# Encoder layer with adaptive modulation, differential and latent attention, feed-forward

A Trainium2 kernel in Tile, and a series of changes to it. Each change is traced through the code, then its result is given.

The kernel computes one encoder layer over 256 rows of width 2048, held as two row tiles of 128 partitions in `xt`. Large matrix products go through `block`, which loads weight rows by DMA into `raw` tiles, splits them into `hi` and `lo` parts and issues three matmuls per pair of operands into PSUM, after which `evac` moves the sums out. The attention part has eight differential heads, built from `qk` and `dv`, and eight latent heads, built from `kn`, `krz`, `qn` and `qr`; both use `softmax_rows`. Python generators emit the work, and `run` merges several of them by adding each yielded cost divided by a weight and always stepping the stream with the smallest total. Dependent accesses to a tile execute in the order in which the code emits them, and tiles of one tag share a fixed number of slots.

## The inputs

The reference program's inputs, by name, type and shape:

~~~text
x: float32 [1, 256, 2048]
c: float32 [1, 2048]
positions: int32 [1, 256]
w_ada: float32 [1, 2048, 12288]
b_ada: float32 [1, 12288]
g_norm_mix: float32 [1, 2048]
w_in: float32 [1, 2048, 3904]
lambda_q1: float32 [1, 64]
lambda_k1: float32 [1, 64]
lambda_q2: float32 [1, 64]
lambda_k2: float32 [1, 64]
g_diff_sub: float32 [1, 128]
g_q_a: float32 [1, 512]
w_q_b: float32 [1, 512, 1536]
g_kv_a: float32 [1, 256]
w_kv_b: float32 [1, 256, 2048]
w_out: float32 [1, 2048, 2048]
g_norm_ffn: float32 [1, 2048]
w_ff1: float32 [1, 2048, 8192]
w_ff2: float32 [1, 8192, 2048]
g_final: float32 [2048]
~~~

## The kernel

This version passes the check below. Parts that the changes do not touch are left out, as marked.

~~~python
from contextlib import ExitStack, nullcontext
import numpy as np
import concourse.bass as bass
import concourse.tile as tile
from concourse import mybir
from concourse.bass_isa import ReduceOp
from concourse.masks import make_identity
from concourse._compat import with_exitstack
F32 = mybir.dt.float32
F32R = mybir.dt.float32r
I32 = mybir.dt.int32
AF = mybir.ActivationFunctionType
ALU = mybir.AluOpType
AX = mybir.AxisListType
P = 128
D = 2048
S = 256
T = S // P
KT = D // P
H = 8
DH = 64
DV = 128
ROT = 16
RH = ROT // 2
QL = 512
KVL = 256
NOPE = 128
ROPE = 64
DFF = 8192
QK_COLS = 2 * H * DV
V_COLS = H * DV
LAT = QL + KVL + ROPE
IN_COLS = QK_COLS + V_COLS + LAT
EPS = 1e-6
LAMBDA_INIT = 0.8 - 0.6 * float(np.exp(-0.3 * 0))
GROUPS = ((0, 2), (2, 4), (6, 6), (12, 4))
AHEAD = (1.17, 1.17, 2.632, 1.088, 1.17, 1.17)
RAW_BUFS = 5
EXTRA = ("x0", "x1", "gate")
W_BUFS = 4
ROT_AT = 2
GATE_PE = (False, True)
EARLY_PE = (False, False)
LATE_PE = (False, False)
NSPLIT = 4
FIN_ACT = (1, 3)
LAG = 2
LATE_K = 6
HEAD = 3
TAIL = (3, 2)
LW = 6.4
NA_ = (0, 2, 5, 18, 4, 2, 0)
PRI_ADA = 0
RW = (11.9, 5.6, 0.5, 2.88, 1.44, 28.56, 13.6, 6.8, 336.0, 45.0, 42.0, 3.53, 60.48, 6.0)
FW = (42.0, 2.0, 2, 2)
PRI_ATT = 0
TWO_PI = 2.0 * np.pi
INV_2PI = float(np.float32(1.0 / TWO_PI))
RND = 12582912.0
PI_LO = float(np.nextafter(np.float32(np.pi), np.float32(0)))
HALF_PI_HI = float(np.float32(np.pi / 2))
HALF_PI_LO = float(np.float32(np.pi / 2 - HALF_PI_HI))
def _pieces():
    out, rest = [], TWO_PI
    for _ in range(3):
        m, e = np.frexp(rest)
        piece = float(np.ldexp(np.floor(m * 256.0) / 256.0, e))
        out.append(piece)
        rest -= piece
    out.append(float(np.float32(rest)))
    return out
PIECES = _pieces()
@with_exitstack
def encoder_layer(ctx: ExitStack, tc: tile.TileContext, x, c, positions, w_ada, b_ada, g_norm_mix, w_in,
# ... lines 75 to 78 left out
    XQ, BQ = sy, sy
    def kview(w):
        return w.rearrange("(kt p) n -> p kt n", p=P)
    w_ada_v, w_in_v, w_q_v, w_kv_v = kview(w_ada), kview(w_in), kview(w_q_b), kview(w_kv_b)
    w_out_v, w_ff1_v, w_ff2_v = kview(w_out), kview(w_ff1), kview(w_ff2)
    const = ctx.enter_context(tc.tile_pool(name="const", bufs=1))
    wp = ctx.enter_context(tc.tile_pool(name="wp", bufs=1))
    act = ctx.enter_context(tc.tile_pool(name="act", bufs=1))
    small = ctx.enter_context(tc.tile_pool(name="small", bufs=4))
    psum = ctx.enter_context(tc.tile_pool(name="psum", bufs=4, space=bass.MemoryType.PSUM))
    banks = {"mm": 4, "at": 3, "gv": 1}
    def bank(name, tag="at"):
        return psum.tile([P, 512], F32, tag=tag, name=name, bufs=banks[tag])
    ring = {"n": 0, "extra": ()}
    def raw_tile(shape, name):
        if ring["extra"]:
            ring["n"] += 1
            i = ring["n"] % (RAW_BUFS + len(ring["extra"]))
            if i >= RAW_BUFS:
                return act.tile(shape, F32, tag=ring["extra"][i - RAW_BUFS], name=name)
        return wp.tile(shape, F32, tag="raw", name=name, bufs=RAW_BUFS)
    def split(shape, src, name):
        hi = wp.tile(shape, F32R, tag="hi", name=name + "_hi", bufs=W_BUFS)
        lo = wp.tile(shape, F32R, tag="lo", name=name + "_lo", bufs=W_BUFS)
        s.copy(hi, src)
        v.tensor_tensor(lo, src, hi.bitcast(F32), ALU.subtract)
        return hi, lo
    def splits(w, raw, name, ext):
        if not ext:
            return [split([P, w], raw[:, i, :], f"{name}{i}") for i in range(2)]
        hi = act.tile([P, 2, w], F32R, tag="n0", name=name + "_hi")
        lo = act.tile([P, 2, w], F32R, tag="n1", name=name + "_lo")
        for i in range(2):
            s.copy(hi[:, i, :], raw[:, i, :])
            v.tensor_tensor(lo[:, i, :], raw[:, i, :], hi[:, i, :].bitcast(F32), ALU.subtract)
        return [(hi[:, i, :], lo[:, i, :]) for i in range(2)]
    def rstd_of(ss, n, name, eps=EPS):
        w = ss.shape[-1]
        ms = small.tile([P, w], F32, tag=f"ms{w}", name=name + "_ms")
        v.tensor_scalar(ms, ss, 1.0 / n, eps, op0=ALU.mult, op1=ALU.add)
        r = small.tile([P, w], F32, tag=f"rs{w}", name=name + "_rs")
        g.tensor_tensor(r, ms, mhalf[:, 0:w], ALU.pow)
        return r
    def rstd_sum(ssp, n, name):
        ms = small.tile([P, 1], F32, tag="ms1", name=name + "_ms")
        junk = small.tile([P, 4], F32, tag="ssj", name=name + "_sj")
        s.activation(junk, ssp, AF.Identity, bias=eps4, scale=1.0 / n, accum_out=ms)
        r = small.tile([P, 1], F32, tag="rs1", name=name + "_rs")
        g.tensor_tensor(r, ms, mhalf[:, 0:1], ALU.pow)
        return r
    def run(*streams):
        todo = [[0.0, i, w, it] for i, (w, it) in enumerate(streams)]
        while todo:
            todo.sort(key=lambda e: (e[0], e[1]))
            e = todo[0]
            try:
                e[0] += next(e[3]) / e[2]
            except StopIteration:
                todo.pop(0)
    def prio(off, it):
        it = iter(it)
        while True:
            with tc.high_priority(offset=off) if off else nullcontext():
                r = next(it, None)
            if r is None:
                return
            yield r
    def chain(*its):
        for it in its:
            yield from it
    ident = const.tile([P, P], F32, name="ident")
    make_identity(nc, ident)
    ones = const.tile([P, 1], F32, name="ones")
    g.memset(ones, 1.0)
    mhalf = const.tile([P, 16], F32, name="mhalf")
    g.memset(mhalf, -0.5)
    eps4 = const.tile([P, 1], F32, name="eps4")
    g.memset(eps4, EPS / 4)
    def load_x(name, q=sy):
        tiles = [act.tile([P, D], F32, tag=f"x{t}", name=f"{name}{t}") for t in range(T)]
        for t in range(T):
            q.dma_start(tiles[t], x[t * P:(t + 1) * P, :])
        return tiles
    cols = const.tile([P, P], F32, name="cols")
    cs = const.tile([P, KT], F32, name="cs")
    bs1 = const.tile([P, KT], F32, name="bs1")
    gsub = const.tile([P, 1], F32, name="gsub")
    nlam = const.tile([P, 1], F32, name="nlam")
    NA = S + T * RH
    trig = const.tile([P, 2, NA], F32, name="trig")
    cosT, sinT = trig[:, 0, 0:S], trig[:, 1, 0:S]
    mf = const.tile([P, 2, KT], F32, name="mf")
    col = {}
    def ccol(nm, i=0, n=1):
        return cols[:, col[nm] + i:col[nm] + i + n]
    mix_stack = ctx.enter_context(ExitStack())
    proj_pool = mix_stack.enter_context(tc.tile_pool(name="proj", bufs=1))
    qk = [proj_pool.tile([P, QK_COLS], F32, tag=f"qk{t}", name=f"qk{t}") for t in range(T)]
    dv = [proj_pool.tile([P, V_COLS], F32, tag=f"dv{t}", name=f"dv{t}") for t in range(T)]
    lat = [proj_pool.tile([P, LAT], F32, tag=f"lat{t}", name=f"lat{t}") for t in range(T)]
    p1_stack = ctx.enter_context(ExitStack())
    p1 = p1_stack.enter_context(tc.tile_pool(name="p1", bufs=1))
    xt = load_x("x_in")
    def stage_cols(name, srcs, base):
        stage = p1.tile([P, P], F32, name=name)
        rows = 0
        for nm, src, n in srcs:
            (s if base == 0 else sy).dma_start(stage[rows:rows + n, :], src.rearrange("(r p) -> r p", p=P))
            for k, (sub, off) in nm.items():
                col[k] = base + rows + off
            rows += n
        pst = bank(name + "_ps")
        pe.transpose(pst[:, 0:rows], stage[0:rows, :], ident[0:rows, 0:rows])
        v.tensor_copy(cols[:, base:base + rows], pst[:, 0:rows])
    stage_cols("stage_a", (({"c": (16, 0)}, c, 16), ({"b_shift": (16, 0), "b_scale": (16, 16)}, b_ada[0:2 * D], 32),
                           ({"g_mix": (16, 0)}, g_norm_mix, 16)), 0)
    cexp = small.tile([P, KT], F32, tag="cexp", name="cexp", bufs=1)
# ... lines 196 to 200 left out
    cpad = const.tile([P, KT, 32], F32, name="cpad")
# ... lines 202 to 204 left out
    def rotary_and_lambda():
# ... lines 206 to 208 left out
        with tc.tile_pool(name="ang", bufs=1) as ap:
            cst = ap.tile([P, 16], F32, name="cst")
            sy.dma_start(cst, consts)
            posi = ap.tile([P, S + T], I32, name="posi")
            sy.dma_start(posi[:, 0:S], positions.partition_broadcast(P))
            sy.dma_start(posi[:, S:S + T], positions.rearrange("(t p) -> p t", p=P))
            lamv = ap.tile([P, 4, DH], F32, name="lamv")
            for i, src in enumerate((lq1, lk1, lq2, lk2)):
                sy.dma_start(lamv[:, i, :], src.partition_broadcast(P))
            lprod = ap.tile([P, 2, DH], F32, name="lprod")
            v.tensor_tensor(lprod[:, 0, :], lamv[:, 0, :], lamv[:, 1, :], ALU.mult)
            v.tensor_tensor(lprod[:, 1, :], lamv[:, 2, :], lamv[:, 3, :], ALU.mult)
            lsum = ap.tile([P, 2], F32, name="lsum")
# ... lines 222 to 225 left out
            posf = ap.tile([P, S + T], F32, name="posf")
            v.tensor_copy(posf, posi)
            ang = ap.tile([P, NA], F32, name="ang")
# ... lines 229 to 232 left out
            kk = ap.tile([P, NA], F32, name="kk")
# ... lines 234 to 244 left out
    def block(w_view, k0, nk, c0, w, lhs_hi, lhs_lo, name, evac, lk0=None, tail=1, rot=0, head=1, mid=None):
        lk0 = k0 if lk0 is None else lk0
        nh = [(0, w // 2), (w // 2, w - w // 2)]
        ps, held = None, []
        for k in range(0, nk, 2):
            raw = raw_tile([P, 2, w], f"{name}_r{k}")
            kr = k0 + (k + rot) % nk
            sy.dma_start(raw, w_view[:, kr:kr + 2, c0:c0 + w])
            held += [(k + i, *hl) for i, hl in enumerate(splits(w, raw, f"{name}_w{k}", len(held) >= W_BUFS))]
            if ps is None:
                ps = [[bank(f"{name}_p{t}{j}", "mm") for j in range(2)] for t in range(T)]
            last = k + 2 >= nk
            if not last and (k + 2 + 2 * tail > nk or k + 2 < 2 * head):
                yield 0.0
                continue
            outer = last or k + 2 == 2 * head > 2
            order = [(t, e) for t in range(T) for e in held] if outer else [(t, e) for e in held for t in range(T)]
            steps = [(t, e, li, j) for t, e in order for li in range(3) for j in range(2)]
            if last and mid:
                steps = steps[:len(steps) // 2] + [(T - 1, e, li, j) for j in range(2) for e in held for li in range(3)]
            for n_, (t, (kk, hi, lo), li, j) in enumerate(steps):
                if last and mid and n_ == len(steps) // 2:
                    for jj, (n0, nw) in enumerate(nh):
                        evac(0, jj, n0, nw, ps[0][jj][:, 0:nw])
                    mid()
                n0, nw = nh[j]
                lhs, rhs = ((lhs_hi, hi), (lhs_hi, lo), (lhs_lo, hi))[li]
                pe.matmul(ps[t][j][:, 0:nw], lhsT=lhs[(lk0 + kk) // 8][:, (lk0 + kk) % 8, t * P:(t + 1) * P],
                          rhs=rhs[:, n0:n0 + nw], start=(kk == 0 and li == 0), stop=(kk == nk - 1 and li == 2))
            if last:
                for t in range(1 if mid else 0, T):
                    for j, (n0, nw) in enumerate(nh):
                        evac(t, j, n0, nw, ps[t][j][:, 0:nw])
            yield 2.6 * len(held) * w / 1024
            held = []
    def ada_cols(which, k0, nk, name, hold):
# ... lines 281 to 292 left out
        ev = small.tile([P, 512], F32, tag="tmp", name=name + "_ev", bufs=2)
        s.copy(ev[:, 0:w], pg[:, 0:w])
        hold.append(ev)
    def ada_group(gi):
        k0, nk = GROUPS[gi]
        while nk > 0:
            n = min(nk, 4)
            yield from ada_part(k0, n)
            k0, nk = k0 + n, nk - n
    def ada_part(k0, nk):
# ... lines 303 to 311 left out
        md = small.tile([P, 16], F32, tag="md", name=f"md{gi}", bufs=2)
# ... lines 313 to 324 left out
    def ada_acc(which, half, name, done, late):
        acc = act.tile([P, 1024], F32, tag="adah", name=f"{name}{half}", bufs=2)
# ... lines 327 to 338 left out
    def ada_pe(which, name, done, qts=range(4)):
        for qt in qts:
            acc = small.tile([P, 512], F32, tag="tmp", name=f"{name}{qt}", bufs=2)
# ... lines 342 to 355 left out
    def ada_gate(which, gate, name, late, on_pe=(False, False)):
        def done(acc, half):
            for j in range(2):
                g.partition_all_reduce(gate[:, half * 1024 + j * 512:half * 1024 + (j + 1) * 512],
                                       acc[:, j * 512:(j + 1) * 512], P, ReduceOp.add)
        for half in range(2):
            if on_pe[half]:
                yield from ada_pe(which, name, lambda acc, qt: g.partition_all_reduce(
                    gate[:, qt * 512:(qt + 1) * 512], acc, P, ReduceOp.add), range(2 * half, 2 * half + 2))
            else:
                yield from ada_acc(which, half, name, done, late)
    def mod_cols(acc, w, row, c0, name):
        pcf = bank(name + "_pc")
        n = w // P
        for k in range(n):
            pe.matmul(pcf[:, k:k + 1], lhsT=acc[:, k * P:(k + 1) * P], rhs=ones[:, 0:1], start=True, stop=True)
        dst = mf[:, row, c0:c0 + n]
        if row == 0:
            v.tensor_scalar(dst, pcf[:, 0:n], 1.0, None, op0=ALU.add)
            v.tensor_tensor(dst, dst, ccol("g_ffn", c0, n), ALU.mult)
        else:
            v.tensor_copy(dst, pcf[:, 0:n])
    def ada_ffn(which, row, half, name, late, on_pe):
        if on_pe:
            yield from ada_pe(which, name, lambda acc, qt: mod_cols(acc, 512, row, qt * 4, f"{name}{qt}"),
                              range(2 * half, 2 * half + 2))
        else:
            yield from ada_acc(which, half, name, lambda acc, hf: mod_cols(acc, 1024, row, hf * 8, f"{name}{hf}"), late)
    def pair(name, halves, dt=F32R):
        return [[act.tile([P, 8, S], dt, tag=f"h{hf}{part}", name=f"{name}{hf}{part}") for hf in halves]
                for part in range(2)]
    hT_hi, hT_lo = pair("hT", (0, 1))
    xnT = [act.tile([P, 8, S], F32, tag=f"n{hf}", name=f"xnT{hf}") for hf in range(2)]
    for t in range(T):
        ss = small.tile([P, 1], F32, tag="ss", name=f"ss{t}")
# ... lines 391 to 393 left out
    for kp in range(0, KT, 2):
# ... lines 395 to 401 left out
        else:
            s.copy(dst, pt.rearrange("p (k q) -> p k q", k=2))
    def in_block(gi, part):
        k0, nk = GROUPS[gi]
        c0, w, dst, d0 = ((QK_COLS + V_COLS, LAT, lat, 0), (2048, 1024, dv, 0), (0, 1024, qk, 0),
                          (1024, 1024, qk, 1024))[part]
        def evac(t, j, n0, nw, ps):
            dd = dst[t][:, d0 + n0:d0 + n0 + nw]
            if gi == 0:
                s.copy(dd, ps)
            else:
                v.tensor_tensor(dd, ps, dd, ALU.add)
        return block(w_in_v, k0, nk, c0, w, hT_hi, hT_lo, f"in{gi}_{c0}", evac)
    NG = len(GROUPS)
    ring["extra"] = EXTRA
    run((1.0, ada_group(0)))
    for gi in range(NG - 1):
        k0, nk = GROUPS[gi]
        na = 2 * GROUPS[gi + 1][1]
        run((10.3 * nk, chain(*[in_block(gi, p_) for p_ in range(4)])), (na * AHEAD[gi], ada_group(gi + 1)))
        if gi == NG - 2:
            ring["extra"] = ()
        if gi == ROT_AT:
            rotary_and_lambda()
    p1_stack.close()
    at_stack = mix_stack
    at = at_stack.enter_context(tc.tile_pool(name="at", bufs=1))
    nq = QL // P
    nkv = KVL // P
    cq_hi, cq_lo = (act.tile([P, 8, S], F32R, tag=f"n{i}", name=f"cq{i}") for i in range(2))
    rw = [c_[:, nq + nkv:, :].rearrange("p x q -> p (x q)").rearrange("p (k a b) -> p k a b", k=nq, a=2)
          for c_ in (cq_hi, cq_lo)]
    mla_f = act.tile([P, D], F32, tag="x0", name="mla_f")
    kn = [mla_f[:, i * 512:(i + 1) * 512].rearrange("p (h q) -> p h q", h=2) for i in range(2)]
    vm = [mla_f[:, 1024 + i * 512:1024 + (i + 1) * 512].rearrange("p (t h e) -> p t h e", t=T, h=2) for i in range(2)]
    mla_g = act.tile([P, D], F32, tag="x1", name="mla_g")
# ... lines 438 to 440 left out
    qn_ring = [mla_g[:, 1024 + i * 512:1024 + (i + 1) * 512].rearrange("p (a q) -> p a q", a=2) for i in range(2)]
    for i in range(4):
        g.tensor_copy(swap[:, i * 32:(i + 1) * 32], ident[:, (i ^ 1) * 32:(i ^ 1) * 32 + 32])
    def rope_T(pt, name):
        t1 = small.tile([P, S], F32, tag="r1", name=name + "_r1", bufs=2)
        t2 = small.tile([P, S], F32, tag="r2", name=name + "_r2", bufs=1)
        v.tensor_tensor(t1, pt[:, 0:S], cosT, ALU.mult)
        v.tensor_tensor(t2, pt[:, S:2 * S], sinT, ALU.mult)
        return t1, t2
    def latent_prep():
        g.memset(krz, 0.0)
        kpd = []
        for t in range(T):
            for nm, o, n in (("q", 0, QL), ("kv", QL, KVL)):
                junk = small.tile([P, QL], F32, tag="tmp", name=f"junk{nm}{t}", bufs=2)
                ss = small.tile([P, 1], F32, tag="ss", name=f"ss{nm}{t}")
                s.activation(junk[:, 0:n], lat[t][:, o:o + n], AF.Square, accum_out=ss)
                r = rstd_of(ss, n, f"l{nm}{t}")
                v.tensor_scalar(lat[t][:, o:o + n], lat[t][:, o:o + n], r, None, op0=ALU.mult)
            kp_ = lat[t][:, QL + KVL:LAT]
            kd = at.tile([P, 4, DH], F32, tag="dqT", name=f"kpd{t}", bufs=2)
            g.tensor_copy(kd[:, 0:2, :], kp_.unsqueeze(1).broadcast_to((P, 2, DH)))
            g.tensor_copy(kd[:, 2:4, 0:32], kp_[:, 32:64].unsqueeze(1).broadcast_to((P, 2, 32)))
            g.tensor_copy(kd[:, 2:4, 32:64], kp_[:, 0:32].unsqueeze(1).broadcast_to((P, 2, 32)))
            kpd.append(kd)
        for kp in range(0, nq + nkv, 2):
            pt = bank(f"lT{kp}")
            for i in range(2):
                for t in range(T):
                    pe.transpose(pt[:, i * S + t * P:i * S + (t + 1) * P], lat[t][:, (kp + i) * P:(kp + i + 1) * P],
                                 ident)
            for i in range(2):
                k = kp + i
                gc = ccol("g_q", k) if k < nq else ccol("g_kv", k - nq)
                s.activation(cq_hi[:, k, :], pt[:, i * S:(i + 1) * S], AF.Copy, scale=gc)
                v.scalar_tensor_tensor(cq_lo[:, k, :], pt[:, i * S:(i + 1) * S], gc, cq_hi[:, k, :].bitcast(F32),
                                       op0=ALU.mult, op1=ALU.subtract)
            yield 0.5
        pt = bank("krT")
        for o in range(2):
            for t in range(T):
                pe.transpose(pt[:, o * S + t * P:o * S + (t + 1) * P],
                             kpd[t][:, 2 * o:2 * o + 2, :].rearrange("p a b -> p (a b)"), ident)
        t1, t2 = rope_T(pt, "kr")
        v.tensor_tensor(krz[0:64, 0, :], t1[0:64, :], t2[0:64, :], ALU.add)
        v.tensor_tensor(krz[64:128, 1, :], t1[64:128, :], t2[64:128, :], ALU.add)
        yield 0.5
    def three(ps, pairs):
        m = len(pairs) * 3
        i = 0
        for (ah, al), (bh, bl) in pairs:
            for a_, b_ in ((ah, bh), (ah, bl), (al, bh)):
                pe.matmul(ps, lhsT=a_, rhs=b_, start=(i == 0), stop=(i == m - 1))
                i += 1
    def latent_kv(hp):
        raw = raw_tile([P, nkv, 512], f"kv_r{hp}")
        sy.dma_start(raw, w_kv_v[:, :, hp * 512:(hp + 1) * 512])
        hi, lo = split([P, nkv, 2, 256], raw.rearrange("p k (h e) -> p k h e", h=2), f"kv{hp}")
        pk = bank(f"pk{hp}")
        for i in range(2):
            three(pk[:, i * S:(i + 1) * S],
                  [((hi[:, k, i, 0:P], lo[:, k, i, 0:P]), (cq_hi[:, nq + k, :], cq_lo[:, nq + k, :]))
                   for k in range(nkv)])
        s.copy(kn[hp % 2], pk.rearrange("p (h q) -> p h q", h=2))
        yield 1.3
        pv = bank(f"pv{hp}")
        for t in range(T):
            tl = slice(t * P, (t + 1) * P)
            three(pv[:, t * S:(t + 1) * S], [((cq_hi[:, nq + k, tl], cq_lo[:, nq + k, tl]),
                                              (hi[:, k, :, P:2 * P], lo[:, k, :, P:2 * P])) for k in range(nkv)])
        s.copy(vm[hp % 2], pv.rearrange("p (t h e) -> p t h e", t=T, h=2))
        yield 1.3
    def latent_q(hp, hold):
        raw = raw_tile([P, nq, 384], f"q_r{hp}")
        sy.dma_start(raw, w_q_v[:, :, hp * 384:(hp + 1) * 384])
        qs = [split([P, 2, 2, 192], raw[:, 2 * i:2 * i + 2, :].rearrange("p k (h e) -> p k h e", h=2),
                    f"q{hp}_{i}") for i in range(2)]
        for part in range(2):
            for i in range(2):
                s.copy(rw[part][:, 2 * i:2 * i + 2], qs[i][part].bitcast(F32)[:, :, :, NOPE:192])
        qn = qn_ring[hp % 2]
        pq = bank(f"pq{hp}")
        for i in range(2):
            three(pq[:, i * S:(i + 1) * S],
                  [((qs[k // 2][0][:, k % 2, i, 0:P], qs[k // 2][1][:, k % 2, i, 0:P]), (cq_hi[:, k, :], cq_lo[:, k, :]))
                   for k in range(nq)])
            yield 1.3
        s.copy(qn, pq.rearrange("p (h q) -> p h q", h=2))
        pr_ = bank(f"pr{hp}")
        three(pr_[:, 0:S], [([rw[part][:, k].rearrange("p a b -> p (a b)") for part in range(2)],
                             (cq_hi[:, k, :], cq_lo[:, k, :])) for k in range(nq)])
        s.copy(qx, pr_[:, 0:S])
        pe.matmul(pr_[:, S:2 * S], lhsT=swap, rhs=qx, start=True, stop=True)
        yield 1.8
        qr = at.tile([P, S], F32, tag="qr", name=f"qr{hp}", bufs=1)
        t1, t2 = rope_T(pr_, f"qr{hp}")
        v.tensor_tensor(qr, t1, t2, ALU.add)
        hold.append((qn, qr))
    def softmax_rows(sc, scale, p, sums, name):
        nm = small.tile([P, 2], F32, tag="nm", name=name + "_nm")
        v.tensor_reduce(nm, sc, AX.X, ALU.max, negate=True)
        v.tensor_scalar(nm, nm, scale, None, op0=ALU.mult)
        for i in range(2):
            s.activation(p[:, i, :], sc[:, i, :], AF.Exp, bias=nm[:, i:i + 1], scale=scale,
                         accum_out=sums[:, i:i + 1])
        v.reciprocal(sums, sums)
    def latent_scores(h, qn, qr):
        i = h % 2
        kh = kn[h // 2 % 2][:, i, :]
        sc = bank(f"ms{h}", "mm")
        for t in range(T):
            pe.matmul(sc[:, t * S:(t + 1) * S], lhsT=qn[:, i, t * P:(t + 1) * P], rhs=kh, start=True, stop=False)
            pe.matmul(sc[:, t * S:(t + 1) * S], lhsT=qr[:, t * P:(t + 1) * P], rhs=krz[:, i, :],
                      start=False, stop=True)
        p = p_buf()
        sums = small.tile([P, 2], F32, tag="sums", name=f"msum{h}")
        softmax_rows(sc.rearrange("p (t k) -> p t k", t=2), float((NOPE + ROPE) ** -0.5), p, sums, f"m{h}")
        for t in range(T):
            s.mul(p[:, t, :], p[:, t, :], sums[:, t:t + 1])
        return p
    def latent_probs_T(h, p):
        tp = bank(f"mtp{h}")
        for kt in range(T):
            for t in range(T):
                pe.transpose(tp[:, kt * S + t * P:kt * S + (t + 1) * P], p[:, t, kt * P:(kt + 1) * P], ident)
        pT = pT_buf()
        s.copy(pT, tp.rearrange("p (k q) -> p k q", k=2))
        return pT
    def latent_out(h, pT):
        po = bank(f"mo{h}")
        for kt in range(T):
            pe.matmul(po[:, 0:S], lhsT=vm[h // 2 % 2][:, kt, h % 2, :], rhs=pT[:, kt, :],
                      start=(kt == 0), stop=(kt == T - 1))
        s.copy(om_hi[0][:, h, :], po[:, 0:S])
        v.tensor_tensor(om_lo[0][:, h, :], po[:, 0:S], om_hi[0][:, h, :].bitcast(F32), ALU.subtract)
    def diff_rope(part):
        for t in range(T):
            gv = qk[t][:, part * 1024:(part + 1) * 1024].rearrange("p (g e) -> p g e", e=DH)
            ng = 2 * H
            x1, x2 = gv[:, :, 0:RH], gv[:, :, RH:ROT]
            cb = trig[:, 0, S + t * RH:S + (t + 1) * RH].unsqueeze(1).broadcast_to((P, ng, RH))
            sb = trig[:, 1, S + t * RH:S + (t + 1) * RH].unsqueeze(1).broadcast_to((P, ng, RH))
            t1 = small.tile([P, ng, RH], F32, tag="r1", name=f"d1{part}{t}", bufs=2)
            t2 = small.tile([P, ng, RH], F32, tag="r2", name=f"d2{part}{t}", bufs=1)
            v.tensor_tensor(t1, x1, sb, ALU.mult)
            v.tensor_tensor(t2, x2, sb, ALU.mult)
            v.tensor_tensor(x1, x1, cb, ALU.mult)
            v.tensor_tensor(x2, x2, cb, ALU.mult)
            v.tensor_tensor(x1, x1, t2, ALU.subtract)
            v.tensor_tensor(x2, x2, t1, ALU.add)
            yield 0.1
    def diff_heads_T(h):
        pt = bank(f"dT{h}")
        for o in range(2):
            for t in range(T):
                pe.transpose(pt[:, o * S + t * P:o * S + (t + 1) * P],
                             qk[t][:, o * 1024 + h * P:o * 1024 + (h + 1) * P], ident)
        qT = at.tile([P, S], F32, tag="dqT", name=f"dqT{h}", bufs=2)
        s.copy(qT, pt[:, 0:S])
        z = kz[h % 2]
        s.copy(z[0:64, 0, :], pt[0:64, S:2 * S])
        v.tensor_copy(z[64:128, 1, :], pt[64:128, S:2 * S])
        return qT, z
    def diff_scores(h, qT, z):
        ps = []
        for t in range(T):
            sc = bank(f"ds{h}{t}", "mm")
            pe.matmul(sc, lhsT=qT[:, t * P:(t + 1) * P], rhs=z.rearrange("p a b -> p (a b)"), start=True, stop=True)
            p = p_buf()
            sums = small.tile([P, 2], F32, tag="sums", name=f"dsum{h}{t}")
            softmax_rows(sc.rearrange("p (t k) -> p t k", t=2), float(DH ** -0.5), p, sums, f"d{h}{t}")
            v.tensor_tensor(sums[:, 1:2], sums[:, 1:2], nlam, ALU.mult)
            s.mul(p[:, 0, :], p[:, 0, :], sums[:, 0:1])
            v.scalar_tensor_tensor(p[:, 0, :], p[:, 1, :], sums[:, 1:2], p[:, 0, :], op0=ALU.mult, op1=ALU.add)
            ps.append(p)
        return ps
    def diff_probs_T(h, ps):
        tp = bank(f"dtp{h}")
        pT = pT_buf()
        for t in range(T):
            for kt in range(T):
                pe.transpose(tp[:, kt * S + t * P:kt * S + (t + 1) * P], ps[t][:, 0, kt * P:(kt + 1) * P], ident)
        s.copy(pT, tp.rearrange("p (k q) -> p k q", k=2))
        return pT
    def diff_out(h, pT):
        po = bank(f"do{h}")
        for t in range(T):
            for kt in range(T):
                pe.matmul(po[:, t * P:(t + 1) * P], lhsT=pT[:, kt, t * P:(t + 1) * P],
                          rhs=dv[kt][:, h * P:(h + 1) * P], start=(kt == 0), stop=(kt == T - 1))
        for t in range(T):
            s.mul(qk[t][:, h * P:(h + 1) * P], po[:, t * P:(t + 1) * P], 2.0 ** -32)
    def diff_norm():
        for t in range(T):
            o_ = qk[t][:, 0:1024]
            sq = qk[t][:, 1024:2048]
            o3 = o_.rearrange("p (h e) -> p h e", e=P)
            v.tensor_scalar(o_, o_, 2.0 ** 60, -(2.0 ** 60), op0=ALU.min, op1=ALU.max)
            s.activation(sq, o_, AF.Square)
            ss = small.tile([P, H], F32, tag="ss8", name=f"dss{t}")
            v.tensor_reduce(ss, sq.rearrange("p (h e) -> p h e", e=P), AX.X, ALU.add)
            r = rstd_of(ss, DV, f"dr{t}", eps=EPS * 2.0 ** -64)
            fin = small.tile([P, H], F32, tag="fin8", name=f"fin{t}")
            v.tensor_scalar(fin, ss, 2.0 ** 64, None, op0=ALU.is_lt)
            v.tensor_tensor(r, r, fin, ALU.mult)
            v.tensor_tensor(o3, o3, r.unsqueeze(2).broadcast_to((P, H, P)), ALU.mult)
            yield 0.1
        for hp in range(H // 2):
            pt = bank(f"oT{hp}")
            for i in range(2):
                for t in range(T):
                    h = 2 * hp + i
                    pe.transpose(pt[:, i * S + t * P:i * S + (t + 1) * P], qk[t][:, h * P:(h + 1) * P], ident)
            p3 = pt.rearrange("p (h q) -> p h q", h=2)
            hs = slice(2 * hp, 2 * hp + 2)
            s.activation(od_hi[0][:, hs, :], p3, AF.Copy, scale=gsub)
            v.scalar_tensor_tensor(od_lo[0][:, hs, :], p3, gsub, od_hi[0][:, hs, :].bitcast(F32),
                                   op0=ALU.mult, op1=ALU.subtract)
            yield 0.5
    def row_sums(name):
        return [small.tile([P, 4], F32, tag="ssp", name=f"{name}{t}", bufs=4) for t in range(T)]
    def mixer_out(n0, lhs, sums, mid=None):
        def evac(t, j, o, w, ps):
            sl = slice(n0 + o, n0 + o + w)
            tmp = small.tile([P, 512], F32, tag="tmp", name=f"mix{n0}{t}{j}", bufs=2)
            v.tensor_tensor(tmp, ps, gate_m[:, sl], ALU.mult)
            v.tensor_tensor(xt[t][:, sl], xt[t][:, sl], tmp, ALU.add)
            q = (n0 + o) // 512
            s.activation(tmp, xt[t][:, sl], AF.Square, accum_out=sums[t][:, q:q + 1])
        yield from block(w_out_v, 0, KT, n0, 1024, *lhs, f"out{n0}", evac, tail=TAIL[0] if n0 else 1, rot=H, mid=mid)
    gate_m = act.tile([P, D], F32, tag="gate", name="gate_m")
    late = []
    def flush():
        if late:
            late.pop()()
        yield 0.0
    def ada_rows(half, on_pe):
        yield from ada_ffn(4, 0, half, "scale_f", late, on_pe[0])
        yield from ada_ffn(3, 1, half, "shift_f", late, on_pe[1])
    ada_m = chain(ada_gate(2, gate_m, "gate_m", late, GATE_PE), flush(), ada_rows(0, EARLY_PE))
    ada_l = ada_rows(1, LATE_PE)
    ada_m = prio(PRI_ADA, ada_m)
    def take(it, n):
        for _ in range(n):
            r = next(it, None)
            if r is None:
                return
            yield r
# ... lines 689 to 695 left out
    asc = [act.tile([P, D], F32, tag=f"h1{i}", name=f"asc{i}") for i in range(2)]
    p_ring = [asc[i // 4][:, i % 4 * 512:(i % 4 + 1) * 512].rearrange("p (a q) -> p a q", a=2) for i in range(6)]
    if LAG > 1:
        p_ring += [lat[t][:, 0:512].rearrange("p (a q) -> p a q", a=2) for t in range(T)]
        p_ring.append(at.tile([P, 2, S], F32, tag="px", name="px"))
    kz = [asc[1][:, 1024 + i * 512:1024 + (i + 1) * 512].rearrange("p (a q) -> p a q", a=2) for i in range(2)]
    cnt = {"p": 0, "pT": 0}
    def p_buf():
        cnt["p"] += 1
        return p_ring[cnt["p"] % len(p_ring)]
    def pT_buf():
        cnt["pT"] += 1
        return at.tile([P, 2, S], F32, tag="pT", name=f"pT{cnt['pT']}", bufs=2)
# ... lines 709 to 740 left out
    def mod(dst, src, k):
        if k % 2 == 0:
            v.tensor_scalar(dst, src, mf[:, 0, k:k + 1], mf[:, 1, k:k + 1], op0=ALU.mult, op1=ALU.add)
        else:
            s.activation(dst, src, AF.Identity, bias=mf[:, 1, k:k + 1], scale=mf[:, 0, k:k + 1])
    rs, h2_hi, h2_lo = {}, [], []
    def h2_first(t):
# ... lines 748 to 756 left out
        xs = proj_pool.tile([P, 1024], F32, tag=f"qk{t}", name=f"xs{t}")
        tl = slice(t * P, (t + 1) * P)
        for q in range(2):
            sl = slice(q * 512, (q + 1) * 512)
            if q == 0:
                v.tensor_scalar(xs[:, sl], xt[t][:, sl], rs[t], None, op0=ALU.mult)
            else:
                s.mul(xs[:, sl], xt[t][:, sl], rs[t])
        for q in range(2):
            pt = bank(f"h2a{t}{q}")
            tmp = small.tile([P, 512], F32, tag="tmp", name=f"h2a{t}{q}t", bufs=2)
# ... lines 768 to 773 left out
            hq = h2_hi[0][:, 4 * q:4 * q + 4, tl]
            s.copy(hq, t3)
            v.tensor_tensor(h2_lo[0][:, 4 * q:4 * q + 4, tl], t3, hq.bitcast(F32), ALU.subtract)
    run((42.0, chain(out0, mixer_out(1024, mix_lhs, x1_sums, mid=lambda: h2_first(0)))),
        (RW[13], chain(ada_m, take(ada_l, 1), flush(), take(ada_l, NA_[5]))))
    h2_first(1)
    mix_stack.close()
# ... lines 781 to 783 left out
    ff = ctx.enter_context(tc.tile_pool(name="ff", bufs=1))
    acc = [ff.tile([P, D], F32, name=f"acc{t}") for t in range(T)]
    def h2_second():
        for t in range(T):
            for q in (2, 3):
                sl = slice(q * 512, (q + 1) * 512)
                if t == 0:
                    v.tensor_scalar(acc[t][:, sl], xt[t][:, sl], rs[t], None, op0=ALU.mult)
                else:
                    s.mul(acc[t][:, sl], xt[t][:, sl], rs[t])
        for k in range(8, 16):
            pt = bank(f"h2T{k}")
            for t in range(T):
                pe.transpose(pt[:, t * P:(t + 1) * P], acc[t][:, k * P:(k + 1) * P], ident)
            tmp = small.tile([P, S], F32, tag="r1", name=f"h2t{k}", bufs=2)
            mod(tmp, pt[:, 0:S], k)
            s.copy(h2_hi[1][:, k - 8, :], tmp)
            v.tensor_tensor(h2_lo[1][:, k - 8, :], tmp, h2_hi[1][:, k - 8, :].bitcast(F32), ALU.subtract)
    FC = 1024
    NCH = DFF // FC
    gate_f = None
    if NSPLIT < 4:
        gate_f = act.tile([P, D], F32, tag="gate", name="gate_f")
    parts = [ff.tile([P, T, FC], F32, tag=("rl", "gfin", "part")[i], name=f"part{i}") if i < 3 else
             act.tile([P, T, FC], F32, tag="gate", name=f"part{i}") for i in range(NSPLIT)]
    ada_f = None if gate_f is None else chain(ada_gate(5, gate_f, "gate_f", late), flush())
    def ff1_first(ci):
        def evac(t, j, o, w, ps):
            s.copy(parts[ci][:, t, o:o + w], ps)
        yield from block(w_ff1_v, 0, 8, ci * FC, FC, h2_hi, h2_lo, f"f1a_{ci}", evac,
                         head=HEAD if ci == 0 else 1)
    def ff1(ci, hold):
        split_k = ci < NSPLIT
        rl = parts[0] if ci == 0 and split_k else ff.tile([P, T, FC], F32, tag="rl", name=f"rl{ci}")
        def evac(t, j, o, w, ps):
            dst = rl[:, t, o:o + w]
            if split_k:
                part = parts[ci][:, t, o:o + w]
                v.tensor_tensor(part, ps, part, ALU.add)
                s.activation(dst, part, AF.Relu)
            else:
                s.activation(dst, ps, AF.Relu)
            v.tensor_tensor(dst, dst, dst, ALU.mult)
        k0 = 8 if split_k else 0
        yield from block(w_ff1_v, k0, KT - k0, ci * FC, FC, h2_hi, h2_lo, f"f1_{ci}", evac)
        hold.append(rl)
    def ff_T(ci, rl):
        f_hi = act.tile([P, FC // P, S], F32R, tag="n0", name=f"fh{ci}")
        f_lo = act.tile([P, FC // P, S], F32R, tag="n1", name=f"fl{ci}")
        for kp in range(0, FC // P, 2):
            pt = bank(f"fT{ci}_{kp}")
            for i in range(2):
                for t in range(T):
                    pe.transpose(pt[:, i * S + t * P:i * S + (t + 1) * P], rl[:, t, (kp + i) * P:(kp + i + 1) * P], ident)
            p3 = pt.rearrange("p (k q) -> p k q", k=2)
            s.copy(f_hi[:, kp:kp + 2, :], p3)
            v.tensor_tensor(f_lo[:, kp:kp + 2, :], p3, f_hi[:, kp:kp + 2, :].bitcast(F32), ALU.subtract)
        return [f_hi], [f_lo]
    def ff2(ci, f_hi, f_lo, last):
        nks = FC // P
        def evac_for(n0):
            def evac(t, j, o, w, ps):
                sl = slice(n0 + o, n0 + o + w)
                if ci == 0:
                    s.copy(acc[t][:, sl], ps)
                elif not last:
                    v.tensor_tensor(acc[t][:, sl], ps, acc[t][:, sl], ALU.add)
                    if ci == NCH - 2:
                        v.tensor_tensor(acc[t][:, sl], acc[t][:, sl], gate_f[:, sl], ALU.mult)
                        v.tensor_tensor(xt[t][:, sl], xt[t][:, sl], acc[t][:, sl], ALU.add)
                else:
                    q = (n0 + o) // 512
                    v.tensor_tensor(acc[t][:, sl], ps, gate_f[:, sl], ALU.mult)
                    v.tensor_tensor(xt[t][:, sl], xt[t][:, sl], acc[t][:, sl], ALU.add)
                    junk = small.tile([P, 512], F32, tag="tmp", name=f"sq{n0}{t}{j}", bufs=2)
                    s.activation(junk, xt[t][:, sl], AF.Square, accum_out=x2_sums[t][:, q:q + 1])
                    if n0 == 0:
                        v.tensor_tensor(acc[t][:, sl], xt[t][:, sl], gfin[:, sl], ALU.mult)
                    if q == 3:
                        finish(t)
            return evac
        for n0 in (0, 1024):
            yield from block(w_ff2_v, ci * nks, nks, n0, 1024, f_hi, f_lo, f"f2_{ci}_{n0}", evac_for(n0), lk0=0,
                             tail=TAIL[1] if last and n0 else 1)
    x2_sums = row_sums("x2s")
    def finish(t):
        r = rstd_sum(x2_sums[t], D, f"fin{t}")
        for q in (2, 3):
            sl = slice(q * 512, (q + 1) * 512)
            v.tensor_tensor(acc[t][:, sl], xt[t][:, sl], gfin[:, sl], ALU.mult)
        for q in range(4):
            sl = slice(q * 512, (q + 1) * 512)
            if q in FIN_ACT:
                s.mul(acc[t][:, sl], acc[t][:, sl], r)
            else:
                v.tensor_scalar(acc[t][:, sl], acc[t][:, sl], r, None, op0=ALU.mult)
            if q % 2 == 1:
                so = slice((q - 1) * 512, (q + 1) * 512)
                sy.dma_start(out[t * P:(t + 1) * P, so], acc[t][:, so])
    run((42.0, chain(*[ff1_first(ci) for ci in range(NSPLIT)])), (LW, ada_l))
    if late:
        run((1.0, flush()))
    h2_second()
    pend = None
    for ci in range(NCH + 1):
        hold = []
        if ci == NSPLIT and ada_f is None:
            gate_f = act.tile([P, D], F32, tag="gate", name="gate_f")
            ada_f = chain(ada_gate(5, gate_f, "gate_f", late), flush())
        na = 0 if ada_f is None or ci == 0 else 3 if NSPLIT == 4 else 2
        if ci < NCH:
            run((42.0, ff1(ci, hold)), (2.0, take(ada_f, na)))
        if pend is not None:
            last = ci == NCH
            run((42.0, ff2(ci - 1, *pend, last)), (2.0, take(ada_f, na)))
        if ci < NCH:
            pend = ff_T(ci, hold[0])
        if ci == 5:
            gfin = ff.tile([P, D], F32, tag="gfin", name="gfin")
            sy.dma_start(gfin, g_final.partition_broadcast(P))
_INS = ["x", "c", "positions", "w_ada", "b_ada", "g_norm_mix", "w_in", "lambda_q1", "lambda_k1", "lambda_q2",
        "lambda_k2", "g_diff_sub", "g_q_a", "w_q_b", "g_kv_a", "w_kv_b", "w_out", "g_norm_ffn", "w_ff1", "w_ff2",
        "g_final"]
def _consts():
    def inv(dim, theta):
        e = (np.arange(0, dim, 2).astype(np.float32) / np.float32(dim)).astype(np.float32)
        return (np.float32(1.0) / np.power(np.float32(theta), e).astype(np.float32)).astype(np.float32)
    t = np.zeros((P, 16), np.float32)
    t[:, 0] = np.tile(inv(ROPE, 10000.0), P // (ROPE // 2))
    t[:, 1] = np.where(np.arange(P) % ROPE < ROPE // 2, -1.0, 1.0)
    t[:, 2:2 + RH] = inv(ROT, 500000.0)[None, :]
    return t
def kernel(**inputs):
# ... lines 917 to 927 left out
    for name in _INS + ["consts"]:
        a = arrays[name]
        args.append(nc.dram_tensor(name, a.shape, mybir.dt.from_np(a.dtype), kind="ExternalInput").ap())
    args.append(nc.dram_tensor("out", (S, D), F32, kind="ExternalOutput").ap())
# ... lines 932 to 936 left out
~~~

## The check

Each version is built for the chip and then run in the instruction-level simulator with its race detector on. The run must end, and the outputs must be finite and agree with the reference within bounds. A version can fail by a data race (a PSUM bank conflict among them), a semaphore race, a deadlock, NaN or inf, wrong values, a read of memory that it has not written, or a refusal by the build. The simulator fills memory that was never written with NaN and refuses most reads of bytes that still belong to an earlier tile. Tile gives a tile its slot at its first write; tiles of one tag take their slots in the order in which the code first writes them, while other ready work may be reordered; a deadlock over slots is found when the kernel is built.

## Change 1, to the kernel above

This one passes the check and is taken as given; a later change starts from it.

~~~diff
--- before.py
+++ after.py
@@ -51,7 +51,7 @@
 LW = 6.4
 NA_ = (0, 2, 5, 18, 4, 2, 0)
 PRI_ADA = 0
-RW = (11.9, 5.6, 0.5, 2.88, 1.44, 28.56, 13.6, 6.8, 336.0, 45.0, 42.0, 3.53, 60.48, 6.0)
+RW = (11.9, 5.6, 0.5, 2.88, 1.44, 28.56, 13.6, 6.8, 336.0, 45.0, 42.0, 3.53, 60.48, 8.5)
 FW = (42.0, 2.0, 2, 2)
 PRI_ATT = 0
 TWO_PI = 2.0 * np.pi
~~~

## Change 2, on top of change 1

~~~diff
--- before.py
+++ after.py
@@ -48,6 +48,7 @@
 LATE_K = 6
 HEAD = 3
 TAIL = (3, 2)
+AHEAD_H2 = 3
 LW = 6.4
 NA_ = (0, 2, 5, 18, 4, 2, 0)
 PRI_ADA = 0
@@ -791,6 +792,7 @@
                     v.tensor_scalar(acc[t][:, sl], xt[t][:, sl], rs[t], None, op0=ALU.mult)
                 else:
                     s.mul(acc[t][:, sl], xt[t][:, sl], rs[t])
+        yield 0.0
         for k in range(8, 16):
             pt = bank(f"h2T{k}")
             for t in range(T):
@@ -799,6 +801,8 @@
             mod(tmp, pt[:, 0:S], k)
             s.copy(h2_hi[1][:, k - 8, :], tmp)
             v.tensor_tensor(h2_lo[1][:, k - 8, :], tmp, h2_hi[1][:, k - 8, :].bitcast(F32), ALU.subtract)
+            if k % 2 == 1:
+                yield 1.0
     FC = 1024
     NCH = DFF // FC
     gate_f = None
@@ -848,9 +852,6 @@
                     s.copy(acc[t][:, sl], ps)
                 elif not last:
                     v.tensor_tensor(acc[t][:, sl], ps, acc[t][:, sl], ALU.add)
-                    if ci == NCH - 2:
-                        v.tensor_tensor(acc[t][:, sl], acc[t][:, sl], gate_f[:, sl], ALU.mult)
-                        v.tensor_tensor(xt[t][:, sl], xt[t][:, sl], acc[t][:, sl], ALU.add)
                 else:
                     q = (n0 + o) // 512
                     v.tensor_tensor(acc[t][:, sl], ps, gate_f[:, sl], ALU.mult)
@@ -865,6 +866,13 @@
         for n0 in (0, 1024):
             yield from block(w_ff2_v, ci * nks, nks, n0, 1024, f_hi, f_lo, f"f2_{ci}_{n0}", evac_for(n0), lk0=0,
                              tail=TAIL[1] if last and n0 else 1)
+    def fold_acc():
+        for q in range(4):
+            sl = slice(q * 512, (q + 1) * 512)
+            for t in range(T):
+                v.tensor_tensor(acc[t][:, sl], acc[t][:, sl], gate_f[:, sl], ALU.mult)
+                v.tensor_tensor(xt[t][:, sl], xt[t][:, sl], acc[t][:, sl], ALU.add)
+                yield 1.0
     x2_sums = row_sums("x2s")
     def finish(t):
         r = rstd_sum(x2_sums[t], D, f"fin{t}")
@@ -883,7 +891,9 @@
     run((42.0, chain(*[ff1_first(ci) for ci in range(NSPLIT)])), (LW, ada_l))
     if late:
         run((1.0, flush()))
-    h2_second()
+    h2s = h2_second()
+    for _ in range(AHEAD_H2):
+        next(h2s)
     pend = None
     for ci in range(NCH + 1):
         hold = []
@@ -891,13 +901,20 @@
             gate_f = act.tile([P, D], F32, tag="gate", name="gate_f")
             ada_f = chain(ada_gate(5, gate_f, "gate_f", late), flush())
         na = 0 if ada_f is None or ci == 0 else 3 if NSPLIT == 4 else 2
-        if ci < NCH:
+        if ci == 0:
+            blk = ff1(0, hold)
+            for _ in blk:
+                next(h2s, None)
+        elif ci < NCH:
             run((42.0, ff1(ci, hold)), (2.0, take(ada_f, na)))
         if pend is not None:
             last = ci == NCH
-            run((42.0, ff2(ci - 1, *pend, last)), (2.0, take(ada_f, na)))
+            extra = (8.0, resid) if last else (2.0, take(ada_f, na))
+            run((42.0, ff2(ci - 1, *pend, last)), extra)
         if ci < NCH:
             pend = ff_T(ci, hold[0])
+        if ci == NCH - 1:
+            resid = fold_acc()
         if ci == 5:
             gfin = ff.tile([P, D], F32, tag="gfin", name="gfin")
             sy.dma_start(gfin, g_final.partition_broadcast(P))
~~~

The change makes `h2_second` a generator stepped alongside `ff1(0)`, and moves the gating of `acc` into `xt` to `fold_acc`, interleaved with the last `ff2`. Two things are to be checked: whether `h2_hi[1]` and `h2_lo[1]` columns are written before the matmuls of `ff1(0)` read them, and whether `fold_acc` consumes each `acc` slice before the last chunk's `evac` overwrites it.

`h2_second` pauses after its `acc` writes and then after every odd `k`, so the three `next(h2s)` calls emit columns 8 to 11. `ff1(0)` runs `block` with `k0` 8 and `nk` 8, and each of its yields steps `h2s` once. The yield after columns 8 and 9 emits 12 and 13, and the next emits 14 and 15. Every column precedes its matmul.

In the last `run`, a step of `ff2`'s first `block` costs 5.2 / 42 = 0.1238 and a step of `fold_acc` costs 1 / 8 = 0.125. `ff2` goes first at 0. Its fourth step, which calls `evac`, stands at 0.3714, ahead of the fourth fold at 0.375. Folded so far are (q 0, t 0), (q 0, t 1) and (q 1, t 0).

`v.tensor_tensor(acc[t][:, sl], ps, gate_f[:, sl], ALU.mult)` then overwrites `acc[1][:, 512:1024]`, which still held the sum of chunks 0 to 6. The late fold multiplies the rewritten slice by `gate_f` instead. Later, `evac` for q 3 at 0.7429 likewise precedes its folds at 0.75 and 0.875. Those slices of the output are wrong.

Verdict: it gives wrong values.

Result: the version gave wrong values.

~~~text
output 0 (1, 256, 2048): relative error 6.133e-01 (under 2e-2 is asked for); farthest at (0, 211, 610): -44.65788269042969 for 46.854393005371094
~~~

## Change 3, to the kernel above

~~~diff
--- before.py
+++ after.py
@@ -32,6 +32,7 @@
 LAT = QL + KVL + ROPE
 IN_COLS = QK_COLS + V_COLS + LAT
 EPS = 1e-6
+MLA_SCALE = float((NOPE + ROPE) ** -0.5)
 LAMBDA_INIT = 0.8 - 0.6 * float(np.exp(-0.3 * 0))
 GROUPS = ((0, 2), (2, 4), (6, 6), (12, 4))
 AHEAD = (1.17, 1.17, 2.632, 1.088, 1.17, 1.17)
@@ -441,11 +442,14 @@
     qn_ring = [mla_g[:, 1024 + i * 512:1024 + (i + 1) * 512].rearrange("p (a q) -> p a q", a=2) for i in range(2)]
     for i in range(4):
         g.tensor_copy(swap[:, i * 32:(i + 1) * 32], ident[:, (i ^ 1) * 32:(i ^ 1) * 32 + 32])
-    def rope_T(pt, name):
+    def rope_T(pt, name, scale=None):
         t1 = small.tile([P, S], F32, tag="r1", name=name + "_r1", bufs=2)
         t2 = small.tile([P, S], F32, tag="r2", name=name + "_r2", bufs=1)
-        v.tensor_tensor(t1, pt[:, 0:S], cosT, ALU.mult)
-        v.tensor_tensor(t2, pt[:, S:2 * S], sinT, ALU.mult)
+        for t_, o, tr in ((t1, 0, cosT), (t2, S, sinT)):
+            if scale is None:
+                v.tensor_tensor(t_, pt[:, o:o + S], tr, ALU.mult)
+            else:
+                v.scalar_tensor_tensor(t_, pt[:, o:o + S], scale, tr, op0=ALU.mult, op1=ALU.mult)
         return t1, t2
     def latent_prep():
         g.memset(krz, 0.0)
@@ -481,7 +485,7 @@
             for t in range(T):
                 pe.transpose(pt[:, o * S + t * P:o * S + (t + 1) * P],
                              kpd[t][:, 2 * o:2 * o + 2, :].rearrange("p a b -> p (a b)"), ident)
-        t1, t2 = rope_T(pt, "kr")
+        t1, t2 = rope_T(pt, "kr", MLA_SCALE)
         v.tensor_tensor(krz[0:64, 0, :], t1[0:64, :], t2[0:64, :], ALU.add)
         v.tensor_tensor(krz[64:128, 1, :], t1[64:128, :], t2[64:128, :], ALU.add)
         yield 0.5
@@ -536,14 +540,11 @@
         t1, t2 = rope_T(pr_, f"qr{hp}")
         v.tensor_tensor(qr, t1, t2, ALU.add)
         hold.append((qn, qr))
-    def softmax_rows(sc, scale, p, sums, name):
+    def softmax_rows(sc, p, sums, name):
         nm = small.tile([P, 2], F32, tag="nm", name=name + "_nm")
         v.tensor_reduce(nm, sc, AX.X, ALU.max, negate=True)
-        v.tensor_scalar(nm, nm, scale, None, op0=ALU.mult)
         for i in range(2):
-            s.activation(p[:, i, :], sc[:, i, :], AF.Exp, bias=nm[:, i:i + 1], scale=scale,
-                         accum_out=sums[:, i:i + 1])
-        v.reciprocal(sums, sums)
+            s.activation(p[:, i, :], sc[:, i, :], AF.Exp, bias=nm[:, i:i + 1], scale=1.0, accum_out=sums[i])
     def latent_scores(h, qn, qr):
         i = h % 2
         kh = kn[h // 2 % 2][:, i, :]
@@ -554,7 +555,8 @@
                       start=False, stop=True)
         p = p_buf()
         sums = small.tile([P, 2], F32, tag="sums", name=f"msum{h}")
-        softmax_rows(sc.rearrange("p (t k) -> p t k", t=2), float((NOPE + ROPE) ** -0.5), p, sums, f"m{h}")
+        softmax_rows(sc.rearrange("p (t k) -> p t k", t=2), p, [sums[:, i:i + 1] for i in range(2)], f"m{h}")
+        v.reciprocal(sums, sums)
         for t in range(T):
             s.mul(p[:, t, :], p[:, t, :], sums[:, t:t + 1])
         return p
@@ -596,22 +598,25 @@
                 pe.transpose(pt[:, o * S + t * P:o * S + (t + 1) * P],
                              qk[t][:, o * 1024 + h * P:o * 1024 + (h + 1) * P], ident)
         qT = at.tile([P, S], F32, tag="dqT", name=f"dqT{h}", bufs=2)
-        s.copy(qT, pt[:, 0:S])
+        s.mul(qT, pt[:, 0:S], float(DH ** -0.5))
         z = kz[h % 2]
         s.copy(z[0:64, 0, :], pt[0:64, S:2 * S])
         v.tensor_copy(z[64:128, 1, :], pt[64:128, S:2 * S])
         return qT, z
+    s0_all = const.tile([P, T, H], F32, name="s0_all")
+    ss_all = const.tile([P, T, H], F32, name="ss_all")
     def diff_scores(h, qT, z):
         ps = []
         for t in range(T):
             sc = bank(f"ds{h}{t}", "mm")
             pe.matmul(sc, lhsT=qT[:, t * P:(t + 1) * P], rhs=z.rearrange("p a b -> p (a b)"), start=True, stop=True)
             p = p_buf()
-            sums = small.tile([P, 2], F32, tag="sums", name=f"dsum{h}{t}")
-            softmax_rows(sc.rearrange("p (t k) -> p t k", t=2), float(DH ** -0.5), p, sums, f"d{h}{t}")
-            v.tensor_tensor(sums[:, 1:2], sums[:, 1:2], nlam, ALU.mult)
-            s.mul(p[:, 0, :], p[:, 0, :], sums[:, 0:1])
-            v.scalar_tensor_tensor(p[:, 0, :], p[:, 1, :], sums[:, 1:2], p[:, 0, :], op0=ALU.mult, op1=ALU.add)
+            s0 = s0_all[:, t, h:h + 1]
+            s1 = small.tile([P, 1], F32, tag="s1", name=f"dsum{h}{t}")
+            softmax_rows(sc.rearrange("p (t k) -> p t k", t=2), p, [s0, s1], f"d{h}{t}")
+            v.reciprocal(s1, s1)
+            v.scalar_tensor_tensor(s1, s1, nlam, s0, op0=ALU.mult, op1=ALU.mult)
+            v.scalar_tensor_tensor(p[:, 0, :], p[:, 1, :], s1, p[:, 0, :], op0=ALU.mult, op1=ALU.add)
             ps.append(p)
         return ps
     def diff_probs_T(h, ps):
@@ -630,20 +635,19 @@
                           rhs=dv[kt][:, h * P:(h + 1) * P], start=(kt == 0), stop=(kt == T - 1))
         for t in range(T):
             s.mul(qk[t][:, h * P:(h + 1) * P], po[:, t * P:(t + 1) * P], 2.0 ** -32)
+            junk = small.tile([P, P], F32, tag="sqj", name=f"sqj{h}{t}", bufs=1)
+            s.activation(junk, po[:, t * P:(t + 1) * P], AF.Square, scale=2.0 ** -32, accum_out=ss_all[:, t, h:h + 1])
     def diff_norm():
-        for t in range(T):
-            o_ = qk[t][:, 0:1024]
-            sq = qk[t][:, 1024:2048]
-            o3 = o_.rearrange("p (h e) -> p h e", e=P)
-            v.tensor_scalar(o_, o_, 2.0 ** 60, -(2.0 ** 60), op0=ALU.min, op1=ALU.max)
-            s.activation(sq, o_, AF.Square)
-            ss = small.tile([P, H], F32, tag="ss8", name=f"dss{t}")
-            v.tensor_reduce(ss, sq.rearrange("p (h e) -> p h e", e=P), AX.X, ALU.add)
-            r = rstd_of(ss, DV, f"dr{t}", eps=EPS * 2.0 ** -64)
-            fin = small.tile([P, H], F32, tag="fin8", name=f"fin{t}")
-            v.tensor_scalar(fin, ss, 2.0 ** 64, None, op0=ALU.is_lt)
-            v.tensor_tensor(r, r, fin, ALU.mult)
-            v.tensor_tensor(o3, o3, r.unsqueeze(2).broadcast_to((P, H, P)), ALU.mult)
+        z2, ms, r, fin = [small.tile([P, T, H], F32, tag=f"dn{i}", name=f"dn{i}", bufs=1) for i in range(4)]
+        v.tensor_tensor(z2, s0_all, s0_all, ALU.mult)
+        v.scalar_tensor_tensor(ms, z2, DV * EPS * 2.0 ** -64, ss_all, op0=ALU.mult, op1=ALU.add)
+        v.tensor_scalar(ms, ms, 1.0 / DV, 2.0 ** 120, op0=ALU.mult, op1=ALU.min)
+        g.tensor_tensor(r.rearrange("p t h -> p (t h)"), ms.rearrange("p t h -> p (t h)"), mhalf, ALU.pow)
+        v.scalar_tensor_tensor(fin, z2, 2.0 ** 64, ss_all, op0=ALU.mult, op1=ALU.is_gt)
+        v.tensor_tensor(r, r, fin, ALU.mult)
+        for t in range(T):
+            o3 = qk[t][:, 0:1024].rearrange("p (h e) -> p h e", e=P)
+            v.tensor_tensor(o3, o3, r[:, t, :].unsqueeze(2).broadcast_to((P, H, P)), ALU.mult)
             yield 0.1
         for hp in range(H // 2):
             pt = bank(f"oT{hp}")
~~~

The change moves score scaling out of `softmax_rows` into `krz` and `qT`, defers the first softmax's division to `diff_norm` through `s0_all`, and moves the square sums to `diff_out` through `ss_all`. Two things are to be checked: whether the `kn` and `krz` terms of `latent_scores` each carry `MLA_SCALE` exactly once, and whether `diff_norm` yields the earlier normalised, finite rows from `s0_all` and `ss_all`.

`latent_scores` accumulates two products: `qn` against `kh`, a slice of `kn`, and `qr` against `krz`. `rope_T(pt, "kr", MLA_SCALE)` multiplies both halves of `krz` by 192 ** -0.5 = 0.0722, and `qr` is built with no scale. `kn` is still `s.copy(kn[hp % 2], pk.rearrange("p (h q) -> p h q", h=2))`, and `qn` is a plain copy too. `softmax_rows` now passes `scale=1.0`. The rotary term carries the factor once and the `kn` term not at all, so the latter is 13.86 times too large.

In `diff_scores`, `s1` becomes `nlam` times s0 / s1, so `p[:, 0, :]` is s0 times the earlier difference. `ss_all` then holds s0² · 2^-64 times the square sum, and `ms` gains s0² · 2^-64 · `EPS`; s0 cancels in the product with `r`. With the maximum subtracted, s0 lies between 1 and 256. That place holds for finite rows.

`nm` is the negated maximum of the same mixed logits, so `Exp` stays finite. The latent weights are still those of different logits, and `latent_out` sums `vm` with them into `om_hi`: the values are wrong.

Verdict: it gives wrong values.

Result: the version gave wrong values.

~~~text
output 0 (1, 256, 2048): relative error 1.112e+00 (under 2e-2 is asked for); farthest at (0, 3, 719): -77.27942657470703 for 30.639074325561523
~~~

## Change 4, to the kernel above

This one passes the check and is taken as given; later changes start from it.

~~~diff
--- before.py
+++ after.py
@@ -601,6 +601,8 @@
         s.copy(z[0:64, 0, :], pt[0:64, S:2 * S])
         v.tensor_copy(z[64:128, 1, :], pt[64:128, S:2 * S])
         return qT, z
+    s0_all = const.tile([P, T, H], F32, name="s0_all")
+    ss_all = const.tile([P, T, H], F32, name="ss_all")
     def diff_scores(h, qT, z):
         ps = []
         for t in range(T):
~~~

## Change 5, on top of change 4

~~~diff
--- before.py
+++ after.py
@@ -32,6 +32,7 @@
 LAT = QL + KVL + ROPE
 IN_COLS = QK_COLS + V_COLS + LAT
 EPS = 1e-6
+MLA_SCALE = float((NOPE + ROPE) ** -0.5)
 LAMBDA_INIT = 0.8 - 0.6 * float(np.exp(-0.3 * 0))
 GROUPS = ((0, 2), (2, 4), (6, 6), (12, 4))
 AHEAD = (1.17, 1.17, 2.632, 1.088, 1.17, 1.17)
@@ -441,11 +442,14 @@
     qn_ring = [mla_g[:, 1024 + i * 512:1024 + (i + 1) * 512].rearrange("p (a q) -> p a q", a=2) for i in range(2)]
     for i in range(4):
         g.tensor_copy(swap[:, i * 32:(i + 1) * 32], ident[:, (i ^ 1) * 32:(i ^ 1) * 32 + 32])
-    def rope_T(pt, name):
+    def rope_T(pt, name, scale=None):
         t1 = small.tile([P, S], F32, tag="r1", name=name + "_r1", bufs=2)
         t2 = small.tile([P, S], F32, tag="r2", name=name + "_r2", bufs=1)
-        v.tensor_tensor(t1, pt[:, 0:S], cosT, ALU.mult)
-        v.tensor_tensor(t2, pt[:, S:2 * S], sinT, ALU.mult)
+        for t_, o, tr in ((t1, 0, cosT), (t2, S, sinT)):
+            if scale is None:
+                v.tensor_tensor(t_, pt[:, o:o + S], tr, ALU.mult)
+            else:
+                v.scalar_tensor_tensor(t_, pt[:, o:o + S], scale, tr, op0=ALU.mult, op1=ALU.mult)
         return t1, t2
     def latent_prep():
         g.memset(krz, 0.0)
@@ -501,7 +505,7 @@
             three(pk[:, i * S:(i + 1) * S],
                   [((hi[:, k, i, 0:P], lo[:, k, i, 0:P]), (cq_hi[:, nq + k, :], cq_lo[:, nq + k, :]))
                    for k in range(nkv)])
-        s.copy(kn[hp % 2], pk.rearrange("p (h q) -> p h q", h=2))
+        s.mul(kn[hp % 2], pk.rearrange("p (h q) -> p h q", h=2), MLA_SCALE)
         yield 1.3
         pv = bank(f"pv{hp}")
         for t in range(T):
@@ -536,14 +540,11 @@
         t1, t2 = rope_T(pr_, f"qr{hp}")
         v.tensor_tensor(qr, t1, t2, ALU.add)
         hold.append((qn, qr))
-    def softmax_rows(sc, scale, p, sums, name):
+    def softmax_rows(sc, p, sums, name):
         nm = small.tile([P, 2], F32, tag="nm", name=name + "_nm")
         v.tensor_reduce(nm, sc, AX.X, ALU.max, negate=True)
-        v.tensor_scalar(nm, nm, scale, None, op0=ALU.mult)
         for i in range(2):
-            s.activation(p[:, i, :], sc[:, i, :], AF.Exp, bias=nm[:, i:i + 1], scale=scale,
-                         accum_out=sums[:, i:i + 1])
-        v.reciprocal(sums, sums)
+            s.activation(p[:, i, :], sc[:, i, :], AF.Exp, bias=nm[:, i:i + 1], scale=1.0, accum_out=sums[i])
     def latent_scores(h, qn, qr):
         i = h % 2
         kh = kn[h // 2 % 2][:, i, :]
@@ -554,7 +555,8 @@
                       start=False, stop=True)
         p = p_buf()
         sums = small.tile([P, 2], F32, tag="sums", name=f"msum{h}")
-        softmax_rows(sc.rearrange("p (t k) -> p t k", t=2), float((NOPE + ROPE) ** -0.5), p, sums, f"m{h}")
+        softmax_rows(sc.rearrange("p (t k) -> p t k", t=2), p, [sums[:, i:i + 1] for i in range(2)], f"m{h}")
+        v.reciprocal(sums, sums)
         for t in range(T):
             s.mul(p[:, t, :], p[:, t, :], sums[:, t:t + 1])
         return p
@@ -596,7 +598,7 @@
                 pe.transpose(pt[:, o * S + t * P:o * S + (t + 1) * P],
                              qk[t][:, o * 1024 + h * P:o * 1024 + (h + 1) * P], ident)
         qT = at.tile([P, S], F32, tag="dqT", name=f"dqT{h}", bufs=2)
-        s.copy(qT, pt[:, 0:S])
+        s.mul(qT, pt[:, 0:S], float(DH ** -0.5))
         z = kz[h % 2]
         s.copy(z[0:64, 0, :], pt[0:64, S:2 * S])
         v.tensor_copy(z[64:128, 1, :], pt[64:128, S:2 * S])
@@ -609,11 +611,12 @@
             sc = bank(f"ds{h}{t}", "mm")
             pe.matmul(sc, lhsT=qT[:, t * P:(t + 1) * P], rhs=z.rearrange("p a b -> p (a b)"), start=True, stop=True)
             p = p_buf()
-            sums = small.tile([P, 2], F32, tag="sums", name=f"dsum{h}{t}")
-            softmax_rows(sc.rearrange("p (t k) -> p t k", t=2), float(DH ** -0.5), p, sums, f"d{h}{t}")
-            v.tensor_tensor(sums[:, 1:2], sums[:, 1:2], nlam, ALU.mult)
-            s.mul(p[:, 0, :], p[:, 0, :], sums[:, 0:1])
-            v.scalar_tensor_tensor(p[:, 0, :], p[:, 1, :], sums[:, 1:2], p[:, 0, :], op0=ALU.mult, op1=ALU.add)
+            s0 = s0_all[:, t, h:h + 1]
+            s1 = small.tile([P, 1], F32, tag="s1", name=f"dsum{h}{t}")
+            softmax_rows(sc.rearrange("p (t k) -> p t k", t=2), p, [s0, s1], f"d{h}{t}")
+            v.reciprocal(s1, s1)
+            v.scalar_tensor_tensor(s1, s1, nlam, s0, op0=ALU.mult, op1=ALU.mult)
+            v.scalar_tensor_tensor(p[:, 0, :], p[:, 1, :], s1, p[:, 0, :], op0=ALU.mult, op1=ALU.add)
             ps.append(p)
         return ps
     def diff_probs_T(h, ps):
@@ -632,20 +635,19 @@
                           rhs=dv[kt][:, h * P:(h + 1) * P], start=(kt == 0), stop=(kt == T - 1))
         for t in range(T):
             s.mul(qk[t][:, h * P:(h + 1) * P], po[:, t * P:(t + 1) * P], 2.0 ** -32)
+            junk = small.tile([P, P], F32, tag="sqj", name=f"sqj{h}{t}", bufs=1)
+            s.activation(junk, po[:, t * P:(t + 1) * P], AF.Square, scale=2.0 ** -32, accum_out=ss_all[:, t, h:h + 1])
     def diff_norm():
-        for t in range(T):
-            o_ = qk[t][:, 0:1024]
-            sq = qk[t][:, 1024:2048]
-            o3 = o_.rearrange("p (h e) -> p h e", e=P)
-            v.tensor_scalar(o_, o_, 2.0 ** 60, -(2.0 ** 60), op0=ALU.min, op1=ALU.max)
-            s.activation(sq, o_, AF.Square)
-            ss = small.tile([P, H], F32, tag="ss8", name=f"dss{t}")
-            v.tensor_reduce(ss, sq.rearrange("p (h e) -> p h e", e=P), AX.X, ALU.add)
-            r = rstd_of(ss, DV, f"dr{t}", eps=EPS * 2.0 ** -64)
-            fin = small.tile([P, H], F32, tag="fin8", name=f"fin{t}")
-            v.tensor_scalar(fin, ss, 2.0 ** 64, None, op0=ALU.is_lt)
-            v.tensor_tensor(r, r, fin, ALU.mult)
-            v.tensor_tensor(o3, o3, r.unsqueeze(2).broadcast_to((P, H, P)), ALU.mult)
+        z2, ms, r, fin = [small.tile([P, T, H], F32, tag=f"dn{i}", name=f"dn{i}", bufs=1) for i in range(4)]
+        v.tensor_tensor(z2, s0_all, s0_all, ALU.mult)
+        v.scalar_tensor_tensor(ms, z2, DV * EPS * 2.0 ** -64, ss_all, op0=ALU.mult, op1=ALU.add)
+        v.tensor_scalar(ms, ms, 1.0 / DV, 2.0 ** 120, op0=ALU.mult, op1=ALU.min)
+        g.tensor_tensor(r.rearrange("p t h -> p (t h)"), ms.rearrange("p t h -> p (t h)"), mhalf, ALU.pow)
+        v.scalar_tensor_tensor(fin, z2, 2.0 ** 64, ss_all, op0=ALU.mult, op1=ALU.is_gt)
+        v.tensor_tensor(r, r, fin, ALU.mult)
+        for t in range(T):
+            o3 = qk[t][:, 0:1024].rearrange("p (h e) -> p h e", e=P)
+            v.tensor_tensor(o3, o3, r[:, t, :].unsqueeze(2).broadcast_to((P, H, P)), ALU.mult)
             yield 0.1
         for hp in range(H // 2):
             pt = bank(f"oT{hp}")
~~~

The change moves score scaling out of `softmax_rows` into `kn` and `qT`, defers the first softmax's division to `diff_norm`, and moves the square sums to `diff_out`. Two things are to be checked: whether `diff_norm` yields the earlier normalised, finite rows from `s0_all` and `ss_all`, and whether the `kn` and `krz` terms of `latent_scores` each carry `MLA_SCALE` exactly once.

`softmax_rows` leaves both exponentials undivided, with sums s0 and s1. `s1` becomes `nlam` times s0 / s1, so `p[:, 0, :]` is s0 times the earlier difference of softmaxes. `diff_out` writes s0 · 2^-32 times the earlier row into `qk`, and its square sum into `ss_all`. `ms` is then s0² · 2^-64 times (mean square + `EPS`), and multiplying by `r` cancels s0 · 2^-32. Because the row maximum is subtracted, s0 lies between 1 and 256, so finite rows come out as earlier.

In `latent_scores` one matmul pairs `qn` with `kn` and the next adds `qr` against `krz`. `kn` is written by `s.mul(kn[hp % 2], pk.rearrange("p (h q) -> p h q", h=2), MLA_SCALE)`, once scaled by 0.0722. `rope_T` gains a `scale` parameter, but `latent_prep` still calls `rope_T(pt, "kr")`, so `scale` is `None` and `krz` is unscaled; `qr` takes the same branch.

`Exp` now runs with `scale=1.0`, where the version it starts from scaled the whole sum. The rotary term therefore weighs 13.86 times too much against the other. The softmax ranks keys by a different sum, and `latent_out` produces wrong values.

Verdict: it gives wrong values.

Result: the version gave wrong values.

~~~text
output 0 (1, 256, 2048): relative error 1.180e+00 (under 2e-2 is asked for); farthest at (0, 102, 1552): -86.81241607666016 for 14.536050796508789
~~~
